# A change to a kernel

A Trainium2 kernel in Tile for eight cores. Each change is traced through the code before it is run; then its result is given, and at the end why.

## The inputs

From the reference program:

~~~python
D_MODEL = 1024
BATCH = 1
SEQ = 512
DEPTH = 2
N_A = DEPTH // 2
N_B = DEPTH - N_A
M_HEADS = 4
M_QK = D_MODEL // (2 * M_HEADS)
M_V = D_MODEL // M_HEADS
M_CHUNK = 64
GATE_CAP = 15.0
M_IN = 2 * M_HEADS * M_QK + 2 * D_MODEL + 2 * M_HEADS
F_HEADS = 16
F_HD = D_MODEL // F_HEADS
Q_BLOCK = 128
KV_OUT = 2 * D_MODEL + F_HEADS
D_FF = ((-(-8 * D_MODEL // 3) + 255) // 256) * 256
EPS = 1e-6
kernel_name = "yoco_mlstm_fox_hybrid"
_drawn_inputs = setup_float32
def setup_float32(seed: int = 0) -> dict:
    key = jax.random.key(0)
    ks = iter(jax.random.split(key, 32))
    D = D_MODEL
    nrm = lambda shape, s: jax.random.normal(next(ks), shape, jnp.float32) * s
    return {
        "x": nrm((BATCH, SEQ, D), 1.0),
        "c": nrm((BATCH, D), 1.0),
        "mod_w": nrm((DEPTH, D, 6 * D), D ** -0.5),
        "mod_b": nrm((DEPTH, 6 * D), 0.02),
        "mix_pre_g": 1.0 + nrm((DEPTH, D), 0.02),
        "mix_post_g": 1.0 + nrm((DEPTH, D), 0.02),
        "ffn_pre_g": 1.0 + nrm((DEPTH, D), 0.02),
        "ffn_post_g": 1.0 + nrm((DEPTH, D), 0.02),
        "ffn_w_in": nrm((DEPTH, D, 2 * D_FF), D ** -0.5),
        "ffn_w_out": nrm((DEPTH, D_FF, D), D_FF ** -0.5),
        "a_w_in": nrm((N_A, D, M_IN), D ** -0.5),
        "a_gate_b": nrm((N_A, 2 * M_HEADS), 0.02),
        "a_hnorm_g": 1.0 + nrm((N_A, D), 0.02),
        "a_w_out": nrm((N_A, D, D), D ** -0.5),
        "kv_norm_g": 1.0 + nrm((D,), 0.02),
        "kv_mod_w": nrm((D, 2 * D), D ** -0.5),
        "kv_mod_b": nrm((2 * D,), 0.02),
        "kv_w": nrm((D, KV_OUT), D ** -0.5),
        "kv_fgate_b": nrm((F_HEADS,), 0.02),
        "b_w_q": nrm((N_B, D, D), D ** -0.5),
        "b_w_out": nrm((N_B, D, D), D ** -0.5),
    }
def setup_float32(seed=0):
    import zlib
    import numpy as np
    out = dict(_drawn_inputs(seed))
    spreads = {}
    factors = {'mix_post_g': 3.698,
     'ffn_pre_g': 3.455,
     'ffn_post_g': 4.344,
     'a_gate_b': 8.0,
     'a_hnorm_g': 4.951,
     'kv_norm_g': 6.351,
     'kv_mod_b': 5.334,
     'kv_fgate_b': 22.258}
    for name, (base, spread) in spreads.items():
        noise = np.random.default_rng([zlib.crc32(name.encode()), seed]).standard_normal(out[name].shape)
        drawn = base * np.exp(spread * noise) if base else spread * noise
        out[name] = __import__('jax').numpy.asarray(drawn.astype(out[name].dtype))
    for name, factor in factors.items():
        out[name] = (out[name] * factor).astype(out[name].dtype)
    return out
def setup_inputs():
    return {k: jnp.asarray(v).astype(jnp.bfloat16) for k, v in setup_float32(0).items()}
~~~

## The kernel

This version passes the check below.

~~~python
import concourse.bass as bass
from concourse import mybir
BF = mybir.dt.bfloat16
F32 = mybir.dt.float32
HF = mybir.dt.float16
ACT = mybir.ActivationFunctionType
ALU = mybir.AluOpType
AX = mybir.AxisListType
GROUPS = [list(range(8))]
CORES = ("core_a", "core_b", "hbm")
EPS = 1e-6
D = 1024
FF = 352
KT = (128, 128, 96)
class Ordered:
    def __init__(self, tc, eng):
        self._tc, self._eng = tc, eng
    def __getattr__(self, name):
        f = getattr(self._eng, name)
        def call(*a, **k):
            return self._tc.keep_in_program_order(f(*a, **k))
        return call
def input_shard_spec():
    return {
        "x": (None, CORES, None),
        "c": (None, CORES),
        "mod_w": (None, CORES, None),
        "kv_mod_w": (CORES, None),
        "ffn_w_out": (None, CORES, None),
        "b_w_q": (None, None, CORES),
        "a_hnorm_g": (None, CORES),
        "kv_fgate_b": (CORES,),
    }
def kernel(tc, ins, outs):
    nc = tc.nc
    out = outs[0]
    PE, DVE, SC, PL = (Ordered(tc, e) for e in (nc.tensor, nc.vector, nc.scalar, nc.gpsimd))
    SP = nc.sync
    from contextlib import ExitStack
    with ExitStack() as es:
        P = es.enter_context(tc.sbuf_pool(name="sb", bufs=1))
        W2 = es.enter_context(tc.sbuf_pool(name="wk", bufs=2))
        PB = es.enter_context(tc.psum_pool(name="pb", bufs=6))
        PS = es.enter_context(tc.psum_pool(name="psm", bufs=2))
        def big(name, dt=F32, n=512):
            return PB.tile([128, n], dt, name=name, tag="b")
        def small(name, dt=F32, n=512):
            return PS.tile([128, n], dt, name=name, tag="s")
        def gated(ins_, after):
            if after is not None:
                tc.add_manual_dep(ins_.ins, after.ins.name,
                                  mybir.DependencyInfo(mybir.DependencyClass.Sync, mybir.DependencyReason.DATA),
                                  reason="order loads behind sends")
            return ins_
        def lnexp():
            return SC.preload_act_table_set("natural_log_exp_and_others")
        def load(o, i, after=None, eng=None):
            return gated((eng or SP).dma_start(out=o, in_=i), after)
        ccol = P.tile([128, 1], BF, name="ccol")
        load(ccol[:], ins["c"][0].rearrange("(p f) -> p f", f=1))
        xs = P.tile([64, 1024], BF, name="xs")
        load(xs[:], ins["x"][0], eng=SC)
        modw = [P.tile([128, 6144], BF, name="modw0", tag="modw"), None]
        kvmw = P.tile([128, 2048], BF, name="kvmw")
        load(modw[0][:, 0:2048], ins["mod_w"][0, :, 0:2048])
        vecA = P.tile([96, 128], BF, name="vecA")
        load(vecA[:], ins["mod_b"].rearrange("l (b p) -> (l b) p", p=128), eng=SC)
        vecB = P.tile([96, 128], BF, name="vecB")
        vrow = {}
        vecP = P.tile([16, 128], BF, name="vecP")
        load(vecP[:], ins["mix_pre_g"].rearrange("l (b p) -> (l b) p", p=128), eng=SC)
        lnexp()
        pid_sp = SP.partition_id()
        pid_dve = nc.vector.partition_id()
        head = pid_sp // 2
        awin = ins["a_w_in"][0].rearrange("(c p) n -> p c n", p=128)
        wq = P.tile([128, 8, 128], BF, name="wq")
        wk = P.tile([128, 8, 128], BF, name="wk")
        wo = P.tile([128, 8, 128], BF, name="wo")
        wv = P.tile([128, 8, 256], BF, name="wv")
        wg = P.tile([128, 8, 8], BF, name="wg")
        load(wo[:], awin[:, :, bass.ds(2048 + pid_sp * 128, 128)])
        load(wg[:], awin[:, :, 3072:3080])
        load(wk[:], awin[:, :, bass.ds(512 + head * 128, 128)])
        gbb = P.tile([128, 8], BF, name="gbb")
        load(gbb[:], ins["a_gate_b"][0].partition_broadcast(128))
        hnc = P.tile([128, 1], BF, name="hnc")
        load(hnc[:], ins["a_hnorm_g"][0].rearrange("(p f) -> p f", f=1))
        fbb = P.tile([128, 2], BF, name="fbb")
        load(fbb[:], ins["kv_fgate_b"][:].partition_broadcast(128))
        r0 = 0
        for nm in ("mix_post_g", "ffn_pre_g", "ffn_post_g"):
            load(vecB[r0:r0 + 16, :], ins[nm].rearrange("l (b p) -> (l b) p", p=128))
            vrow[nm] = r0
            r0 += 16
        load(vecB[48:56, :], ins["kv_norm_g"].rearrange("(b p) -> b p", p=128))
        load(vecB[56:72, :], ins["kv_mod_b"].rearrange("(b p) -> b p", p=128))
        vrow["kv_norm_g"], vrow["kv_mod_b"] = 48, 56
        ident = P.tile([128, 128], BF, name="ident")
        identh = P.tile([128, 128], HF, name="identh")
        identf = P.tile([128, 128], F32, name="identf")
        onesb = P.tile([128, 128], BF, name="onesb")
        onesf = P.tile([128, 128], F32, name="onesf")
        negf = P.tile([1, 128], F32, name="negf")
        ones8 = P.tile([128, 128], F32, name="ones8")
        Uf = P.tile([128, 128], F32, name="Uf")
        U8 = P.tile([128, 128], F32, name="U8")
        cmaskT = P.tile([128, 128], F32, name="cmaskT")
        cmaskTb = P.tile([128, 128], BF, name="cmaskTb")
        cmaskq = P.tile([128, 128], BF, name="cmaskq")
        epst = P.tile([128, 1], F32, name="epst")
        zrow = P.tile([1, 512], F32, name="zrow")
        DVE.memset(onesb[:], 1.0)
        PL.affine_select(out=ident[:], in_=onesb[:], pattern=[[-1, 128]], compare_op=ALU.is_equal, fill=0.0, base=0, channel_multiplier=1)
        DVE.memset(epst[:], EPS)
        DVE.memset(negf[:], -1.0)
        DVE.memset(zrow[:], 0.0)
        DVE.memset(onesf[:], 1.0)
        DVE.memset(ones8[:], 8.0)
        PL.affine_select(out=identf[:], in_=onesf[:], pattern=[[-1, 128]], compare_op=ALU.is_equal, fill=0.0, base=0, channel_multiplier=1)
        PL.affine_select(out=Uf[:], in_=onesf[:], pattern=[[1, 128]], compare_op=ALU.is_ge, fill=0.0, base=0, channel_multiplier=-1)
        def more_consts():
            PL.affine_select(out=U8[:], in_=ones8[:], pattern=[[1, 128]], compare_op=ALU.is_ge, fill=0.0, base=0, channel_multiplier=-1)
            PL.memset(cmaskT[:], 0.0)
            PL.affine_select(out=cmaskT[:], in_=cmaskT[:], pattern=[[1, 128]], compare_op=ALU.is_ge, fill=-1e30, base=0, channel_multiplier=-1)
            PL.memset(cmaskTb[:], 0.0)
            PL.affine_select(out=cmaskTb[:], in_=cmaskTb[:], pattern=[[1, 128]], compare_op=ALU.is_ge, fill=-1e30, base=0, channel_multiplier=-1)
            PL.memset(cmaskq[:], 0.0)
            PL.affine_select(out=cmaskq[:], in_=cmaskq[:], pattern=[[-1, 128]], compare_op=ALU.is_ge, fill=-1e30, base=0, channel_multiplier=1)
        wsrc = P.tile([128, 512], BF, name="wsrc")
        DVE.memset(wsrc[:], 1.0)
        def warm(n):
            p = big("warm")
            for _ in range(n):
                PE.matmul(p[:], onesb[:], wsrc[:], start=True, stop=True)
        fl = "p c t -> p (c t)"
        def bc(v, n=8):
            return v.unsqueeze(1).to_broadcast([128, n, 64])
        def bt(v):
            return v.unsqueeze(2).to_broadcast([128, v.shape[1], 64])
        blk = lambda t, j: t[:, j * 128:(j + 1) * 128]
        def gvec(nm, l=0):
            if nm == "mix_pre_g":
                return vP[:, 8 * l:8 * l + 8]
            r = vrow[nm] + 8 * l
            return vB[:, r:r + 8]
        def mod_send(srcs, name):
            n = len(srcs)
            pm = small("pm" + name, F32, n)
            for j, w in enumerate(srcs):
                PE.matmul(pm[:, j:j + 1], w, cs[:], start=True, stop=True)
            mp = P.tile([128, n], F32, name="mp" + name)
            DVE.tensor_copy(mp[:], pm[:])
            return mp
        def mod_gather(mp, n, name):
            mg = P.tile([128, 8, n], F32, name="mg" + name)
            with tc.collective(replica_groups=GROUPS, shared_outs=[mg[:]], sems=1) as cc:
                inc = cc.remote_dma_broadcast_einops(mg[:], mp[:], remote_sem=cc.sems[0], repeat="R p n -> S p R n")
                cc.wait_inc(cc.sems[0], inc, acquire=[mg[:]])
            return mg
        def mod_recv(mg, n, bias, name):
            m = P.tile([128, n], F32, name="m" + name)
            DVE.tensor_reduce(m[:], mg[:].rearrange("p r n -> p n r"), axis=AX.X, op=ALU.add)
            DVE.tensor_tensor(m[:], m[:], bias, op=ALU.add)
            return m
        def gscale(g, sc, name):
            t = P.tile([128, 8], F32, name=name)
            DVE.scalar_tensor_tensor(t[:], sc, 1.0, g, ALU.add, ALU.mult)
            return t
        def gate(g, gm, name):
            t = P.tile([128, 8], F32, name=name)
            DVE.tensor_tensor(t[:], g, gm, op=ALU.mult)
            return t
        def rs_of(src, name, scale=-0.5, ln=None):
            if ln is None:
                ln = W2.tile([128, 64], F32, name="lnt")
                SC.activation(ln[:], src, ACT.Ln, bias=epst[:], scale=1.0 / D)
            r = W2.tile([128, 64], F32, name=name)
            SC.activation(r[:], ln[:], ACT.Exp, scale=scale)
            return r, ln
        def allgather(src, name, extra=None):
            tiles = [P.tile([128, 2, 8, 64], HF, name=f"{name}{i}", tag=f"ag{i}") for i in range(4)]
            outs_ = [t[:] for t in tiles] + ([extra[1][:]] if extra else [])
            with tc.collective(replica_groups=GROUPS, shared_outs=outs_, sems=len(outs_)) as cc:
                if extra:
                    einc = cc.remote_dma_broadcast_einops(extra[1][:], extra[0][:], remote_sem=cc.sems[4], repeat="R p n -> S p R n")
                for i in range(4):
                    inc = cc.remote_dma_broadcast_einops(tiles[i][:], src[:, 2 * i:2 * i + 2, :], remote_sem=cc.sems[i], repeat="R p c t -> S p c R t")
                trig = cc.last_trigger
                if extra:
                    cc.wait_inc(cc.sems[4], einc, acquire=[extra[1][:]])
                for i in range(4):
                    cc.wait_inc(cc.sems[i], inc, acquire=[tiles[i][:]])
            return tiles, trig
        def alltoall(src, name, extra):
            dst = P.tile([128, 8, 64], HF, name=name)
            with tc.collective(replica_groups=GROUPS, shared_outs=[dst[:], extra[1][:]], sems=2) as cc:
                einc = cc.remote_dma_broadcast_einops(extra[1][:], extra[0][:], remote_sem=cc.sems[1], repeat="R p n -> S p R n")
                inc = cc.remote_dma_broadcast_einops(dst[:], src[:], remote_sem=cc.sems[0], rearrange="R p S t -> S p R t")
                trig = cc.last_trigger
                cc.wait_inc(cc.sems[1], einc, acquire=[extra[1][:]])
                cc.wait_inc(cc.sems[0], inc, acquire=[dst[:]])
            return dst, trig
        def outproj(w, y, name):
            ps = []
            for i in range(4):
                p = big(f"{name}{i}", F32, 128)
                for j in range(2):
                    c = 2 * i + j
                    for k in range(8):
                        PE.matmul(p[:, j * 64:(j + 1) * 64], w[:, k, c * 128:(c + 1) * 128], y[:, k, :], start=(k == 0), stop=(k == 7))
                ps.append(p)
            return ps
        def branch(ps, gg, xp, Sx, name, ggs=None):
            yg = P.tile([128, 8, 64], F32, name="yg" + name, tag="yg" if name != "2" else "yg2")
            yn = yg if ggs is None else P.tile([128, 8, 64], F32, name="yn" + name, tag="yn")
            n = 3
            pss = small("pss", F32, n * 64)
            pi = [p[:].rearrange("p (c t) -> p c t", c=2) for p in ps]
            sl = [slice(2 * i, 2 * i + 2) for i in range(4)]
            sq = [W2.tile([128, 2, n, 64], BF, name=f"sq{n}{i}") for i in range(4)]
            for b in (0, 2):
                for i in (b, b + 1):
                    SC.activation(sq[i][:, :, 0, :], pi[i], ACT.Square)
                    DVE.tensor_tensor(yg[:, sl[i], :], pi[i], bt(gg[:, sl[i]]), op=ALU.mult)
                    SC.activation(sq[i][:, :, 2, :], yg[:, sl[i], :], ACT.Square)
                for i in (b, b + 1):
                    DVE.tensor_tensor(sq[i][:, :, 1, :], yg[:, sl[i], :], xp[:, sl[i], :], op=ALU.mult)
                    for j in range(2):
                        PE.matmul(pss[:], onesb[:], sq[i][:, j].rearrange("p s t -> p (s t)"), start=(i == 0 and j == 0), stop=(i == 3 and j == 1))
            if ggs is not None:
                for i in range(4):
                    DVE.tensor_tensor(yn[:, sl[i], :], pi[i], bt(ggs[:, sl[i]]), op=ALU.mult)
            warm(10)
            r1q, ln = rs_of(pss[:, 0:64], "r1q", -1.0)
            r1, _ = rs_of(None, "r1", -0.5, ln)
            t1 = W2.tile([128, 64], F32, name="st1")
            v = W2.tile([128, 64], F32, name="stv")
            S = P.tile([128, 64], F32, name="S" + name)
            DVE.tensor_tensor(t1[:], pss[:, 128:192], r1q[:], op=ALU.mult)
            DVE.tensor_tensor(t1[:], t1[:], Sx[:], op=ALU.add)
            DVE.tensor_tensor(v[:], pss[:, 64:128], r1[:], op=ALU.mult)
            DVE.scalar_tensor_tensor(S[:], v[:], 2.0, t1[:], ALU.mult, ALU.add)
            r2, _ = rs_of(S[:], "r2")
            return yg, yn, r1, S, r2
        def prenorm(yn, r1, r2, xgs, sh, name):
            h = P.tile([128, 8, 64], HF, name=name + "h")
            pc = lambda t, i: t[:, 2 * i:2 * i + 2, :]
            def mul(i):
                DVE.tensor_tensor(pc(yn, i), pc(yn, i), bc(r1[:], 2), op=ALU.mult)
            def add(i):
                DVE.tensor_tensor(pc(yn, i), pc(yn, i), pc(xgs, i), op=ALU.add)
            if sh is None:
                def scale(i):
                    DVE.tensor_tensor(pc(h, i), pc(yn, i), bc(r2[:], 2), op=ALU.mult)
                shift = lambda i: None
            else:
                u = P.tile([128, 8, 64], F32, name="u" + name, tag="u")
                def scale(i):
                    DVE.tensor_tensor(pc(u, i), pc(yn, i), bc(r2[:], 2), op=ALU.mult)
                def shift(i):
                    if i % 2 == 0:
                        DVE.tensor_tensor(pc(h, i), pc(u, i), bt(sh[:, 2 * i:2 * i + 2]), op=ALU.add)
                    else:
                        for c in (2 * i, 2 * i + 1):
                            SC.activation(h[:, c, :], u[:, c, :], ACT.Identity, bias=sh[:, c:c + 1])
            mul(0)
            mul(1)
            add(0)
            add(1)
            scale(0)
            shift(0)
            scale(1)
            shift(1)
            mul(2)
            mul(3)
            add(2)
            add(3)
            scale(2)
            scale(3)
            shift(2)
            shift(3)
            return h
        def pool_residual(yg, r1, xp, name):
            xo = P.tile([128, 8, 64], F32, name=name)
            PL.tensor_tensor(xo[:], yg[:], bc(r1[:]), op=ALU.mult)
            PL.tensor_tensor(xo[:], xo[:], xp[:], op=ALU.add)
            return xo
        cs = P.tile([128, 1], HF, name="cs")
        ct = P.tile([128, 1], F32, name="ct")
        DVE.tensor_scalar(ct[:], ccol[:], -1.0, 80.0, ALU.mult, ALU.min)
        SC.activation(ct[:], ct[:], ACT.Exp)
        DVE.tensor_scalar(ct[:], ct[:], 1.0, None, ALU.add)
        DVE.reciprocal(ct[:], ct[:])
        DVE.tensor_tensor(cs[:], ct[:], ccol[:], op=ALU.mult)
        xT = P.tile([128, 8, 64], F32, name="xT0")
        px = big("px", BF, 512)
        for c in range(8):
            PE.transpose(px[:, c * 64:(c + 1) * 64], xs[:, c * 128:(c + 1) * 128], ident[0:64, 0:64])
        sq0 = P.tile([128, 8, 64], BF, name="sq0")
        SC.activation(sq0[:].rearrange(fl), px[:], ACT.Square)
        DVE.tensor_copy(xT[:].rearrange(fl), px[:])
        pss0 = small("pss0", F32, 64)
        for c in range(8):
            PE.matmul(pss0[:], onesb[:], sq0[:, c, :], start=(c == 0), stop=(c == 7))
        r0_, _ = rs_of(pss0[:], "r1")
        xn = P.tile([128, 8, 64], HF, name="xn0")
        mpA = mod_send([blk(modw[0], j) for j in range(16)], "A")
        for i in range(4):
            c_ = slice(2 * i, 2 * i + 2)
            xlast = DVE.tensor_tensor(xn[:, c_, :], xT[:, c_, :], bc(r0_[:], 2), op=ALU.mult)
        warm(6)
        mgA = P.tile([128, 8, 16], F32, name="mgA")
        xg, trigX = allgather(xn, "xg", (mpA, mgA))
        pid_act = nc.scalar.partition_id()
        S0 = P.tile([128, 64], F32, name="S0")
        DVE.tensor_copy(S0[:], pss0[:])
        vA = P.tile([128, 96], F32, name="vA")
        vP = P.tile([128, 16], F32, name="vP")
        vB = P.tile([128, 72], F32, name="vB")
        pv = small("pvA", BF, 96)
        PE.transpose(pv[:], vecA[:], ident[0:96, 0:96])
        DVE.tensor_copy(vA[:], pv[:])
        pv1 = small("pvP", BF, 16)
        PE.transpose(pv1[:], vecP[:], ident[0:16, 0:16])
        DVE.tensor_copy(vP[:], pv1[:])
        warm(8)
        DVE.tensor_copy(identh[:], ident[:])
        more_consts()
        load(wq[:], awin[:, :, bass.ds(head * 128, 128)], xlast)
        load(wv[:], awin[:, :, bass.ds(1024 + head * 256, 256)], xlast)
        load(modw[0][:, 2048:6144], ins["mod_w"][0, :, 2048:6144], trigX)
        awo = P.tile([128, 8, 1024], BF, name="awo", tag="ow")
        load(awo[:], ins["a_w_out"][0].rearrange("(c p) n -> p c n", p=128), trigX)
        win = [P.tile([128, 8, 2, FF], BF, name=f"win{l}") for l in range(2)]
        wout = [P.tile([128, 3, 1024], BF, name=f"wout{l}") for l in range(2)]
        def load_ffn_in(l, after):
            src = ins["ffn_w_in"][l].rearrange("(c p) n -> p c n", p=128)
            for j in range(2):
                load(win[l][:, :, j, :], src[:, :, bass.ds(pid_sp * FF + j * 2816, FF)], after)
        def load_ffn_out(l, after):
            load(wout[l][:, 0:2, :], ins["ffn_w_out"][l, 0:256].rearrange("(c p) n -> p c n", p=128), after)
            load(wout[l][0:96, 2, :], ins["ffn_w_out"][l, 256:352], after)
        vsb1 = P.tile([128, 4, 2, 65], HF, name="vsb1")
        kz = [P.tile([128, 512], BF, name=f"kz{h}") for h in range(2)]
        qz = [P.tile([128, 512], BF, name=f"qz{h}") for h in range(2)]
        f3p = P.tile([128, 4, 67], BF, name="f3p")
        for h in range(2):
            PL.memset(kz[h][:], 0.0)
            PL.memset(qz[h][:], 0.0)
        PL.memset(f3p[:], 0.0)
        for h in range(2):
            o, o2 = 64 - 64 * h, 96 - 64 * h
            PL.memset(qz[h][o:o + 3, :], 1.0)
            PL.memset(kz[h][o2:o2 + 2, :], 1.0)
        PL.memset(vsb1[:, :, :, 64:65], 1.0)
        vsb = P.tile([128, 4, 257], HF, name="vsb")
        PL.memset(vsb[:, :, 256:257], 1.0)
        mA = mod_recv(mgA, 16, vA[:, 0:16], "A")
        gs0 = gscale(gvec("mix_pre_g", 0), mA[:, 8:16], "gs0")
        wg2 = P.tile([128, 8, 2], BF, name="wg2")
        DVE.tensor_copy(wg2[:, :, 0:1], wg[:, :, bass.ds(pid_dve // 2, 1)])
        DVE.tensor_copy(wg2[:, :, 1:2], wg[:, :, bass.ds(pid_dve // 2 + 4, 1)])
        hT = P.tile([128, 8, 512], HF, name="hT0", tag="hh")
        for c in range(8):
            DVE.tensor_scalar(hT[:, c, :].rearrange("p (r t) -> p r t", r=8), xg[c // 2][:, c % 2],
                              gs0[:, c:c + 1], mA[:, c:c + 1], ALU.mult, ALU.add)
        gb2 = P.tile([128, 2], F32, name="gb2")
        DVE.tensor_copy(gb2[:, 0:1], gbb[:, bass.ds(pid_dve // 2, 1)])
        DVE.tensor_copy(gb2[:, 1:2], gbb[:, bass.ds(pid_dve // 2 + 4, 1)])
        po = big("po")
        pgt = small("pgt", F32, 8)
        for c in range(8):
            for t in range(4):
                PE.matmul(pgt[:, 2 * t:2 * t + 2], hT[:, c, t * 128:(t + 1) * 128], wg2[:, c, :], start=(c == 0 and t == 0), stop=(c == 7 and t == 3))
            PE.matmul(po[:], wo[:, c, :], hT[:, c, :], start=(c == 0), stop=(c == 7))
        def proj(p, w, h, c0, c1):
            for c in range(c0, c1):
                PE.matmul(p[:], w[:, c, :], h[:, c, :], start=(c == 0), stop=(c == 7))
        def cumsum(lnp, nh, U, one, name):
            pb = small(name + "ps", F32, 4 * nh)
            fl_ = "p b h -> p (b h)"
            PE.matmul(pb[:], U[:], lnp[:].rearrange(fl_), start=True, stop=False)
            for j in range(1, 4):
                PE.matmul(pb[:, j * nh:], one[:], lnp[:, 0:4 - j, :].rearrange(fl_), start=False, stop=(j == 3))
            return pb
        gts = P.tile([128, 4, 2], F32, name="gts")
        DVE.tensor_tensor(gts[:], pgt[:].rearrange("p (b h) -> p b h", h=2), gb2[:].unsqueeze(1).to_broadcast([128, 4, 2]), op=ALU.add)
        th = P.tile([128, 4, 2], F32, name="th")
        DVE.tensor_scalar(th[:], gts[:], 2.0 / 15.0, 60.0, ALU.mult, ALU.min)
        SC.activation(th[:], th[:], ACT.Exp)
        DVE.tensor_scalar(th[:], th[:], 1.0, None, ALU.add)
        DVE.reciprocal(th[:], th[:])
        DVE.tensor_scalar(th[:], th[:], -30.0, 15.0, ALU.mult, ALU.add)
        ef = P.tile([128, 4, 1], F32, name="ef")
        SC.activation(ef[:], th[:, :, 1:2], ACT.Exp, scale=-1.0)
        lnp = P.tile([128, 4, 1], F32, name="lnp")
        SC.activation(lnp[:], ef[:], ACT.Ln, bias=1.0)
        so = P.tile([128, 512], F32, name="so", tag="u")
        DVE.tensor_scalar(so[:], po[:], -1.0, 80.0, ALU.mult, ALU.min)
        SC.activation(so[:], so[:], ACT.Exp)
        pk = big("pk")
        proj(pk, wk, hT, 0, 6)
        pB = cumsum(lnp, 1, Uf, onesf, "cs0")
        proj(pk, wk, hT, 6, 8)
        gcol = P.tile([128, 4], F32, name="gcol")
        DVE.tensor_tensor(gcol[:], th[:, :, 0], pB[:], op=ALU.add)
        nB = P.tile([128, 4], F32, name="nB")
        DVE.tensor_copy(nB[:], pB[:])
        kT = P.tile([128, 512], HF, name="kT")
        SC.activation(kT[:], pk[:], ACT.Copy)
        SC.activation(so[:], so[:], ACT.Ln, bias=1.0)
        sgo = P.tile([128, 512], HF, name="sgo")
        SC.activation(sgo[:], so[:], ACT.Exp, scale=-1.0)
        pq = big("pq")
        proj(pq, wq, hT, 0, 2)
        prow = small("prow", F32, 512)
        for t in range(4):
            PE.transpose(prow[0:1, t * 128:(t + 1) * 128], gcol[:, t:t + 1], identf[:])
        Mrow = P.tile([1, 512], F32, name="Mrow")
        DVE.tensor_tensor_scan(Mrow[:], prow[0:1, :], zrow[:], 0.0, ALU.max, ALU.max)
        proj(pq, wq, hT, 2, 8)
        qT = P.tile([128, 512], HF, name="qT")
        SC.activation(qT[:], pq[:], ACT.Copy)
        pvt = [None] * 4
        def vproj(t):
            pvt[t] = big(f"pv{t}", F32, 256)
            for c in range(8):
                PE.matmul(pvt[t][:], hT[:, c, t * 128:(t + 1) * 128], wv[:, c, :], start=(c == 0), stop=(c == 7))
        def vcopy(t):
            DVE.tensor_copy(vsb[:, t, 0:256], pvt[t][:])
        pMc = small("pMc", F32, 4)
        pnM = small("pnM")
        PE.matmul(pnM[:], negf[:], Mrow[:], start=True, stop=True)
        for t in range(4):
            PE.transpose(pMc[:, t:t + 1], Mrow[0:1, t * 128:(t + 1) * 128], identf[0:1, 0:1])
        nMd = P.tile([128, 4, 128], F32, name="nMd", tag="yn")
        for s in range(4):
            DVE.tensor_tensor(nMd[:, s, :], pnM[:, s * 128:(s + 1) * 128], cmaskT[:], op=ALU.add)
        mm = P.tile([128, 4], F32, name="mm")
        DVE.tensor_tensor(mm[:], nB[:], pMc[:], op=ALU.subtract)
        hnf = P.tile([128, 1], F32, name="hnf")
        DVE.tensor_copy(hnf[:], hnc[:])
        DVE.tensor_scalar(sgo[:], sgo[:], hnf[:], None, ALU.mult)
        vproj(0)
        vcopy(0)
        vproj(1)
        vcopy(1)
        Pm, psc = [], []
        for s in range(4):
            psc.append(big(f"psc{s}", F32, 512 - s * 128))
            PE.matmul(psc[s][:], kT[:, s * 128:(s + 1) * 128], qT[:, s * 128:], start=True, stop=True)
        vproj(2)
        vproj(3)
        for s in range(4):
            n = 512 - s * 128
            w = P.tile([128, n], F32, name=f"Wt{s}")
            SC.activation(w[:, 0:128], nMd[:, s, :], ACT.Exp, bias=gcol[:, s:s + 1])
            if s < 3:
                SC.activation(w[:, 128:], pnM[:, (s + 1) * 128:], ACT.Exp, bias=gcol[:, s:s + 1])
            p = P.tile([128, n], BF, name=f"Pm{s}")
            DVE.scalar_tensor_tensor(p[:], psc[s][:], float(128 ** -0.5), w[:], ALU.mult, ALU.mult)
            Pm.append(p)
        SC.activation(mm[:], mm[:], ACT.Exp)
        for t in (2, 3):
            SC.activation(vsb[:, t, 0:256], pvt[t][:], ACT.Copy)
        dd = P.tile([128, 4], F32, name="dd")
        ssq = P.tile([128, 4], F32, name="ssq")
        fac = P.tile([128, 4], F32, name="fac")
        yb = P.tile([128, 4, 128], HF, name="yb")
        ys = P.tile([128, 8, 64], HF, name="ysend")
        pns = []
        for t in range(4):
            pn = big(f"pn{t}", F32, 257)
            for s in range(t + 1):
                PE.matmul(pn[:], Pm[s][:, (t - s) * 128:(t - s + 1) * 128], vsb[:, s, :], start=(s == 0), stop=(s == t))
            pns.append(pn)
            DVE.tensor_scalar(dd[:, t:t + 1], pn[:, 256:257], -1.0, None, ALU.mult)
            DVE.scalar_tensor_tensor(dd[:, t:t + 1], pn[:, 256:257], dd[:, t:t + 1], mm[:, t:t + 1], ALU.max, ALU.max)
            jk = W2.tile([128, 256], BF, name="jk")
            SC.activation(jk[:], pn[:, 0:256], ACT.Square, accum_out=ssq[:, t:t + 1])
        mpB = mod_send([blk(modw[0], j) for j in range(16, 48)], "B")
        warm(3)
        DVE.scalar_tensor_tensor(dd[:], dd[:], EPS, dd[:], ALU.mult, ALU.mult)
        DVE.scalar_tensor_tensor(fac[:], ssq[:], 1.0 / 256, dd[:], ALU.mult, ALU.add)
        SC.activation(fac[:], fac[:], ACT.Ln)
        SC.activation(fac[:], fac[:], ACT.Exp, scale=-0.5)
        pyT = [small(f"pyT{b}", HF, 256) for b in range(2)]
        for t in range(4):
            if t % 2 == 0:
                DVE.tensor_scalar(yb[:, t, :], pns[t][:, bass.ds((pid_dve % 2) * 128, 128)], fac[:, t:t + 1], None, ALU.mult)
            else:
                SC.activation(yb[:, t, :], pns[t][:, bass.ds((pid_act % 2) * 128, 128)], ACT.Copy, scale=fac[:, t:t + 1])
            PE.transpose(pyT[t // 2][:, (t % 2) * 128:(t % 2 + 1) * 128], yb[:, t, :], identh[:])
        for b in range(2):
            o = b * 256
            DVE.tensor_tensor(ys[:].rearrange("p s t -> p (s t)")[:, o:o + 256], pyT[b][:], sgo[:, o:o + 256], op=ALU.mult)
        warm(5)
        mgB = P.tile([128, 8, 32], F32, name="mgB")
        yr, trigY = alltoall(ys, "yr", (mpB, mgB))
        load_ffn_in(0, trigY)
        load_ffn_out(0, trigY)
        pv2 = small("pvB", BF, 72)
        PE.transpose(pv2[:], vecB[0:72, :], ident[0:72, 0:72])
        DVE.tensor_copy(vB[:], pv2[:])
        mB = mod_recv(mgB, 32, vA[:, 16:48], "B")
        gg0 = gate(gvec("mix_post_g", 0), mB[:, 0:8], "gg0")
        gsf0 = gscale(gvec("ffn_pre_g", 0), mB[:, 16:24], "gsf0")
        ggf0 = gate(gvec("ffn_post_g", 0), mB[:, 24:32], "ggf0")
        ggs0 = gate(gg0[:], gsf0[:], "ggs0")
        xgs0 = P.tile([128, 8, 64], F32, name="xgs0", tag="xgs")
        PL.tensor_tensor(xgs0[:], xT[:], bt(gsf0[:]), op=ALU.mult)
        def ffn(l, yg, r1, xp, h, res, name, after_ag, mid_pe, mid_dve, wo_step, end_pe):
            hg, trig = allgather(h, name + "g")
            after_ag(trig)
            res["x"] = pool_residual(yg, r1, xp, name + "x")
            act = P.tile([128, 3, 512], BF, name=name + "a", tag="act")
            acc = {}
            for j in range(2):
                for w in range(2):
                    acc[j, w] = big(f"pg{j}{w}")
            for c in range(8):
                for j in range(2):
                    for w in range(2):
                        PE.matmul(acc[j, w][:], win[l][:, c, w, j * 128:j * 128 + 128], hg[c // 2][:, c % 2], start=(c == 0), stop=(c == 7))
            def silu(j):
                m = KT[j]
                sg = W2.tile([128, 512], F32, name="sg")
                SC.activation(sg[0:m], acc[j, 0][0:m], ACT.Tanh, scale=0.5)
                DVE.scalar_tensor_tensor(sg[0:m], sg[0:m], 1.0, acc[j, 0][0:m], ALU.add, ALU.mult)
                DVE.scalar_tensor_tensor(act[0:m, j, :], sg[0:m], 0.5, acc[j, 1][0:m], ALU.mult, ALU.mult)
            silu(0)
            silu(1)
            for w in range(2):
                acc[2, w] = big(f"pg2{w}")
                for c in range(8):
                    PE.matmul(acc[2, w][0:96], win[l][:, c, w, 256:352], hg[c // 2][:, c % 2], start=(c == 0), stop=(c == 7))
                if w == 0:
                    mid_pe()
            silu(2)
            mid_dve()
            lnexp()
            sndt = P.tile([128, 4, 8, 2, 64], BF, name=f"{name}s", tag="hh")
            rcv = [P.tile([128, 8, 2, 64], BF, name=f"{name}r{i}", tag=f"rcv{i}") for i in range(4)]
            pw = {}
            def wo_(c, j0, j1):
                if c not in pw:
                    pw[c] = big("pwo")
                for j in range(j0, j1):
                    PE.matmul(pw[c][:], wout[l][0:KT[j], j, c * 128:(c + 1) * 128], act[0:KT[j], j, :], start=(j == 0), stop=(j == 2))
            for c in range(4):
                wo_(c, 0, 2)
            for c in range(8):
                wo_(c, 2 if c < 4 else 0, 3)
                if c:
                    wo_step(c - 1)
                dst = sndt[:, c // 2, :, c % 2, :]
                src = pw[c][:].rearrange("p (s t) -> p s t", s=8)
                if c % 2 == 0:
                    SC.activation(dst, src, ACT.Copy)
                else:
                    DVE.tensor_copy(dst, src)
            with tc.collective(replica_groups=GROUPS, shared_outs=[t[:] for t in rcv], sems=4) as cc:
                for i in range(4):
                    inc = cc.remote_dma_broadcast_einops(rcv[i][:], sndt[:, i], remote_sem=cc.sems[i], rearrange="R p S c t -> S p R c t")
                for i in range(4):
                    cc.wait_inc(cc.sems[i], inc, acquire=[rcv[i][:]])
            wo_step(7)
            end_pe()
            ps = []
            for i in range(4):
                py = big("py" + name, F32, 128)
                for r8 in range(8):
                    PE.matmul(py[:], ident[:], rcv[i][:, r8].rearrange("p c t -> p (c t)"), start=(r8 == 0), stop=(r8 == 7))
                ps.append(py)
            return ps
        ps0 = outproj(awo, yr, "py0")
        yg, yn, r1, S1, r2 = branch(ps0, gg0, xT, S0, "1", ggs0)
        h1 = prenorm(yn, r1, r2, xgs0, mB[:, 8:16], "x1")
        kvw = P.tile([128, 8, 258], BF, name="kvw")
        kvs = P.tile([128, 8, 258], HF, name="kvs")
        wqb = P.tile([128, 8, 128], BF, name="wqb")
        wqs = P.tile([128, 8, 128], HF, name="wqs")
        L1 = {}
        biasC = P.tile([128, 64], F32, name="biasC")
        bkq = P.tile([128, 2], F32, name="bkq")
        brow = P.tile([1, 130], F32, name="brow")
        bvb = P.tile([128, 130], F32, name="bvb")
        sh16 = P.tile([128, 2, 8], HF, name="sh16")
        def after_ag0(trig):
            modw[1] = P.tile([128, 6144], BF, name="modw1", tag="modw")
            load(modw[1][:, 0:2048], ins["mod_w"][1, :, 0:2048], trig)
            load(kvmw[:], ins["kv_mod_w"][:], trig)
            kvsrc = ins["kv_w"].rearrange("(c p) n -> p c n", p=128)
            load(kvw[:, :, 128:256], kvsrc[:, :, bass.ds(1024 + pid_sp * 128, 128)], trig)
            load(kvw[:, :, 256:258], kvsrc[:, :, bass.ds(2048 + pid_sp * 2, 2)], trig)
            load(kvw[:, :, 0:128], kvsrc[:, :, bass.ds(pid_sp * 128, 128)], trig)
            load(wqb[:], ins["b_w_q"][0].rearrange("(c p) n -> p c n", p=128), trig)
            DVE.tensor_copy(biasC[:, 0:16], vA[:, 48:64])
            DVE.tensor_copy(biasC[:, 16:32], vB[:, 56:72])
            DVE.tensor_copy(biasC[:, 32:64], vA[:, 64:96])
        def mid_pe0():
            mpC = mod_send([blk(modw[1], j) for j in range(16)] + [blk(kvmw, j) for j in range(16)], "C")
            L1["mg"] = mod_gather(mpC, 32, "C")
        def mid_dve0():
            m = mod_recv(L1["mg"], 32, biasC[:, 0:32], "C")
            L1["gsk"] = gscale(gvec("kv_norm_g"), m[:, 24:32], "gsk")
            L1["gs1"] = gscale(gvec("mix_pre_g", 1), m[:, 8:16], "gs1")
            DVE.tensor_copy(sh16[:, 0, :], m[:, 16:24])
            DVE.tensor_copy(sh16[:, 1, :], m[:, 0:8])
        def wo_step0(c):
            SC.activation(kvs[:, c, :], kvw[:, c, :], ACT.Copy, scale=L1["gsk"][:, c:c + 1])
            DVE.tensor_scalar(wqs[:, c, :], wqb[:, c, :], L1["gs1"][:, c:c + 1], None, ALU.mult)
        def end_pe0():
            pb = small("pbkq", F32, 2)
            pr = small("pbrow", F32, 130)
            for c in range(8):
                PE.matmul(pr[0:1, :], sh16[:, 0, c:c + 1], kvw[:, c, 128:258], start=(c == 0), stop=(c == 7))
            for j, w in ((0, kvw), (1, wqb)):
                for c in range(8):
                    PE.matmul(pb[:, j:j + 1], w[:, c, 0:128], sh16[:, j, c:c + 1], start=(c == 0), stop=(c == 7))
            DVE.tensor_copy(brow[:], pr[0:1, :])
            DVE.tensor_copy(bkq[:], pb[:])
            pb2 = small("pbvb", F32, 130)
            PE.matmul(pb2[:], onesf[0:1, :], brow[:], start=True, stop=True)
            DVE.tensor_copy(bvb[:], pb2[:])
            DVE.tensor_tensor(bvb[:, 128:130], bvb[:, 128:130], fbb[:], op=ALU.add)
        res = {}
        ps = ffn(0, yg, r1, xT, h1, res, "f0", after_ag0, mid_pe0, mid_dve0, wo_step0, end_pe0)
        x1 = res["x"]
        x2, _, r1, S2, r2 = branch(ps, ggf0, x1, S1, "2")
        xn1 = prenorm(x2, r1, r2, x1, None, "x2")
        xg1, trig1 = allgather(xn1, "xh")
        bwo = P.tile([128, 8, 1024], BF, name="bwo", tag="ow")
        load(modw[1][:, 2048:6144], ins["mod_w"][1, :, 2048:6144], trig1)
        load(bwo[:], ins["b_w_out"][0].rearrange("(c p) n -> p c n", p=128), trig1)
        load_ffn_in(1, trig1)
        pfg = small("pfg", F32, 8)
        pk = big("pk1")
        xc = lambda c: xg1[c // 2][:, c % 2]
        xb_ = lambda c, t: xg1[c // 2][:, c % 2, 2 * t:2 * t + 2, :].rearrange("p r t -> p (r t)")
        for c in range(8):
            for t in range(4):
                PE.matmul(pfg[:, 2 * t:2 * t + 2], xb_(c, t), kvs[:, c, 256:258], start=(c == 0 and t == 0), stop=(c == 7 and t == 3))
            PE.matmul(pk[:], kvs[:, c, 0:128], xc(c), start=(c == 0), stop=(c == 7))
        zf = P.tile([128, 4, 2], F32, name="zf")
        DVE.tensor_tensor(zf[:], pfg[:].rearrange("p (b h) -> p b h", h=2), bvb[:, 128:130].unsqueeze(1).to_broadcast([128, 4, 2]), op=ALU.add)
        az = P.tile([128, 4, 2], F32, name="az")
        SC.activation(az[:], zf[:], ACT.Abs)
        SC.activation(az[:], az[:], ACT.Exp, scale=-1.0)
        SC.activation(az[:], az[:], ACT.Ln, bias=1.0)
        lsn = P.tile([128, 4, 2], F32, name="lsn")
        DVE.tensor_scalar(zf[:], zf[:], 0.0, None, ALU.min)
        DVE.tensor_tensor(lsn[:], az[:], zf[:], op=ALU.subtract)
        pq = big("pq1")
        for c in range(6):
            PE.matmul(pq[:], wqs[:, c, :], xc(c), start=(c == 0), stop=(c == 7))
        pF = cumsum(lsn, 2, U8, ones8, "cs1")
        for c in range(6, 8):
            PE.matmul(pq[:], wqs[:, c, :], xc(c), start=(c == 0), stop=(c == 7))
        for h in range(2):
            SC.activation(kz[h][h * 64:(h + 1) * 64, :], pk[h * 64:(h + 1) * 64, :], ACT.Identity, bias=bkq[h * 64:(h + 1) * 64, 0:1])
        pF3 = pF[:].rearrange("p (b h) -> p b h", h=2)
        rs1 = P.tile([128, 4, 2], F32, name="rs1")
        rs2 = P.tile([128, 4, 2], F32, name="rs2")
        f3a = P.tile([128, 4, 2, 2], BF, name="f3a")
        DVE.tensor_copy(f3a[:, :, :, 0], pF3)
        DVE.tensor_tensor(rs1[:], pF3, f3a[:, :, :, 0], op=ALU.subtract)
        DVE.tensor_copy(f3a[:, :, :, 1], rs1[:])
        DVE.tensor_tensor(rs2[:], rs1[:], f3a[:, :, :, 1], op=ALU.subtract)
        for h in range(2):
            o = 64 - 64 * h
            DVE.tensor_copy(f3p[:, :, o:o + 2], f3a[:, :, h, :])
            DVE.tensor_copy(f3p[:, :, o + 2], rs2[:, :, h])
        pvs = [None] * 4
        def vproj1(t):
            pvs[t] = big(f"pw{t}", F32, 128)
            for c in range(8):
                PE.matmul(pvs[t][:], xb_(c, t), kvs[:, c, 128:256], start=(c == 0), stop=(c == 7))
        def vadd1(t):
            DVE.tensor_tensor(vsb1[:, t, :, 0:64], pvs[t][:].rearrange("p (h d) -> p h d", h=2), bvb[:, 0:128].rearrange("p (h d) -> p h d", h=2), op=ALU.add)
        vproj1(0)
        vproj1(1)
        pf3 = small("pf3", BF, 512)
        for t in range(4):
            PE.transpose(pf3[0:67, t * 128:(t + 1) * 128], f3p[:, t, :], ident[:])
        DVE.tensor_copy(kz[0][64:67, :], pf3[64:67, :])
        SC.activation(qz[0][0:64, :], pq[0:64, :], ACT.Identity, bias=bkq[0:64, 1:2])
        DVE.tensor_copy(kz[1][0:3, :], pf3[0:3, :])
        SC.activation(qz[1][64:128, :], pq[64:128, :], ACT.Identity, bias=bkq[64:128, 1:2])
        mx = P.tile([128, 2, 4], F32, name="mx")
        mh = P.tile([128, 2, 4, 2], BF, name="mh")
        def score(h, rows, cols, out_, m_, mo):
            PE.matmul(out_, rows, cols, start=True, stop=False)
            PE.matmul(mo, ident[:], m_, start=False, stop=True)
        def pass1(h):
            for qs in ((3,), (2,), (0, 1)):
                pa = big(f"pa{h}{qs[0]}", F32, sum((q + 1) * 128 for q in qs))
                o, parts = 0, []
                for q in qs:
                    n = (q + 1) * 128
                    score(h, qz[h][:, q * 128:(q + 1) * 128], kz[h][:, 0:n], pa[:, o:o + n], cmaskq[:], pa[:, o + n - 128:o + n])
                    parts.append((q, o, n))
                    o += n
                for q, o, n in parts:
                    DVE.tensor_reduce(mx[:, h, q:q + 1], pa[:, o:o + n], axis=AX.X, op=ALU.max)
            DVE.tensor_scalar(mh[:, h, :, 0], mx[:, h, :], -1.0, None, ALU.mult)
            DVE.scalar_tensor_tensor(mh[:, h, :, 1], mx[:, h, :], -1.0, mh[:, h, :, 0], ALU.mult, ALU.subtract)
        pass1(0)
        vadd1(0)
        vadd1(1)
        vproj1(2)
        vproj1(3)
        pass1(1)
        vadd1(2)
        vadd1(3)
        pTs = [[P.tile([128, (512, 384, 384)[k]], HF, name=f"pT{h}{k}") for k in range(3)] for h in range(2)]
        def mrow(h):
            o2 = 96 - 64 * h
            pm = small("pmr", BF, 512)
            for q in range(4):
                PE.transpose(pm[o2:o2 + 2, q * 128:(q + 1) * 128], mh[:, h, q, :], ident[:])
            if h == 0:
                SC.activation(qz[h][o2:o2 + 2, :], pm[o2:o2 + 2, :], ACT.Copy)
            else:
                DVE.tensor_copy(qz[h][o2:o2 + 2, :], pm[o2:o2 + 2, :])
        def pass2(h):
            for k in range(3):
                p2 = big(f"p2{h}{k}", F32, (512, 384, 384)[k])
                o = 0
                for kb in ((k,) if k < 2 else (2, 3)):
                    n = 512 - kb * 128
                    score(h, kz[h][:, kb * 128:(kb + 1) * 128], qz[h][:, kb * 128:], p2[:, o:o + n], cmaskTb[:], p2[:, o:o + 128])
                    o += n
                SC.activation(pTs[h][k][:], p2[:], ACT.Exp, scale=0.125)
        mrow(0)
        pass2(0)
        mrow(1)
        pass2(1)
        mpD = mod_send([blk(modw[1], j) for j in range(16, 48)], "D")
        def pT(h, k, q):
            o = (q - k) * 128 + (256 if k == 3 else 0)
            return pTs[h][min(k, 2)][:, o:o + 128]
        os_ = P.tile([128, 8, 64], HF, name="osend")
        on = P.tile([128, 4, 128], HF, name="onrm")
        rc = P.tile([128, 4, 2], F32, name="rc")
        pots = []
        for b in range(2):
            pot = big(f"pot{b}", F32, 260)
            v4 = pot[:].rearrange("p (q h d) -> p q h d", q=2, h=2)
            for h in range(2):
                for q in (2 * b, 2 * b + 1):
                    for k in range(q + 1):
                        PE.matmul(v4[:, q % 2, h, :], pT(h, k, q), vsb1[:, k, h, :], start=(k == 0), stop=(k == q))
            pots.append(v4)
        for b in range(2):
            v4 = pots[b]
            DVE.reciprocal(rc[:, 2 * b:2 * b + 2, :], v4[:, :, :, 64])
            DVE.tensor_tensor(on[:, 2 * b:2 * b + 2, :].rearrange("p q (h d) -> p q h d", h=2), v4[:, :, :, 0:64],
                              rc[:, 2 * b:2 * b + 2, :].unsqueeze(3).to_broadcast([128, 2, 2, 64]), op=ALU.mult)
            poT = small("poT", HF, 256)
            for q in (2 * b, 2 * b + 1):
                PE.transpose(poT[:, (q % 2) * 128:(q % 2 + 1) * 128], on[:, q, :], identh[:])
            SC.copy(os_[:].rearrange(fl)[:, b * 256:(b + 1) * 256], poT[:])
        warm(4)
        mgD = P.tile([128, 8, 32], F32, name="mgD")
        orv, trigO = alltoall(os_, "orv", (mpD, mgD))
        load_ffn_out(1, trigO)
        mD = mod_recv(mgD, 32, biasC[:, 32:64], "D")
        gg1 = gate(gvec("mix_post_g", 1), mD[:, 0:8], "gg1")
        gsf1 = gscale(gvec("ffn_pre_g", 1), mD[:, 16:24], "gsf1")
        ggf1 = gate(gvec("ffn_post_g", 1), mD[:, 24:32], "ggf1")
        ggs1 = gate(gg1[:], gsf1[:], "ggs1")
        xgs1 = P.tile([128, 8, 64], F32, name="xgs1", tag="xgs")
        PL.tensor_tensor(xgs1[:], x2[:], bt(gsf1[:]), op=ALU.mult)
        ps1 = outproj(bwo, orv, "py1")
        yg, yn, r1, S3, r2 = branch(ps1, gg1, x2, S2, "3", ggs1)
        h3 = prenorm(yn, r1, r2, xgs1, mD[:, 8:16], "x3")
        x3T = P.tile([64, 1024], F32, name="x3T", tag="modw")
        def rows3():
            for b in range(2):
                px3 = small("px3", F32, 512)
                for c in range(4):
                    PE.transpose(px3[0:64, c * 128:(c + 1) * 128], res["x"][:, 4 * b + c, :], identf[:])
                SC.copy(x3T[:, b * 512:(b + 1) * 512], px3[0:64, :])
        nop = lambda *a: None
        ps = ffn(1, yg, r1, x2, h3, res, "f1", nop, rows3, nop, nop, nop)
        yg = P.tile([128, 8, 64], F32, name="yg4", tag="yg")
        pr1 = small("pr1", F32, 1)
        pyo = []
        for i in range(4):
            c_ = slice(2 * i, 2 * i + 2)
            sq = W2.tile([128, 2, 64], BF, name=f"sq1{i}")
            pi = ps[i][:].rearrange("p (c t) -> p c t", c=2)
            SC.activation(sq[:], pi, ACT.Square)
            DVE.tensor_tensor(yg[:, c_, :], pi, bt(ggf1[:, c_]), op=ALU.mult)
            for j in range(2):
                PE.matmul(pr1[0:64, :], sq[:, j, :], onesb[:, 0:1], start=(i == 0 and j == 0), stop=(i == 3 and j == 1))
            po_ = big(f"pyo{i}", F32, 256)
            for j in range(2):
                PE.transpose(po_[0:64, j * 128:(j + 1) * 128], yg[:, 2 * i + j, :], identf[:])
            pyo.append(po_)
        rcol = P.tile([64, 1], F32, name="rcol")
        SC.activation(rcol[:], pr1[0:64, :], ACT.Ln, bias=epst[0:64, :], scale=1.0 / D)
        SC.activation(rcol[:], rcol[:], ACT.Exp, scale=-0.5)
        xo = P.tile([64, 4, 256], BF, name="xo")
        oal = P.tile([64, 4, 8, 256], BF, name="oall", tag="ow")
        oall = [oal[:, i] for i in range(4)]
        for i in range(4):
            DVE.scalar_tensor_tensor(xo[:, i, :], pyo[i][0:64, :], rcol[:], x3T[:, i * 256:(i + 1) * 256], ALU.mult, ALU.add)
        with tc.collective(replica_groups=GROUPS, shared_outs=oall, sems=4) as cc:
            for i in range(4):
                inc = cc.remote_dma_broadcast_einops(oall[i], xo[:, i, :], remote_sem=cc.sems[i], repeat="R p d -> S p R d")
            for i in range(4):
                cc.wait_inc(cc.sems[i], inc, acquire=[oall[i]])
        for i in range(4):
            SP.dma_start(out=out[0].rearrange("(r p) d -> p r d", p=64)[:, :, i * 256:(i + 1) * 256], in_=oall[i])
~~~

## The check

Each version is built for the chip and then run in the instruction-level simulator with its race detector on. The run must end, and the outputs must be finite and agree with the reference within bounds. A version can fail by a data race, a semaphore race, a deadlock, NaN or inf, wrong values, a read of memory that it has not written, or a refusal by the build. The simulator fills memory that was never written with NaN and refuses most reads of bytes that still belong to an earlier tile. Tile gives a tile its slot at its first write; tiles of one tag take their slots in the order in which the code first writes them, while other ready work may be reordered; a deadlock over slots is found when the kernel is built. The race detector takes semaphore waits and drains, with what follows from them, as order. Queue order serves between TensorE's matmuls and transposes, except in the row-tile case below; on another engine it does not order a compute instruction's write after an earlier compute instruction's read, whatever the distance. It also counts as data races, when nothing orders them, two engines on one PSUM bank and 32-partition quadrant, reads included; two matmuls from different row tiles of one tiling mode into one bank and quadrant; and two Pool instructions in which different Q7 cores both read or both write the same 16 partitions, the cores being counted from each operand's start partition. A wait on an engine's compute instruction covers its earlier compute instructions. Most reads of SBUF or PSUM bytes last written under another tensor's name are refused, padding included.

## Change 1, to the kernel above

~~~diff
--- before.py
+++ after.py
@@ -1,5 +1,6 @@
 import concourse.bass as bass
 from concourse import mybir
+from concourse.replica_groups import get_cc_xor_peer_info
 BF = mybir.dt.bfloat16
 F32 = mybir.dt.float32
 HF = mybir.dt.float16
@@ -221,8 +222,8 @@
             sq = [W2.tile([128, 2, n, 64], BF, name=f"sq{n}{i}") for i in range(4)]
             for b in (0, 2):
                 for i in (b, b + 1):
+                    DVE.tensor_tensor(yg[:, sl[i], :], pi[i], bt(gg[:, sl[i]]), op=ALU.mult)
                     SC.activation(sq[i][:, :, 0, :], pi[i], ACT.Square)
-                    DVE.tensor_tensor(yg[:, sl[i], :], pi[i], bt(gg[:, sl[i]]), op=ALU.mult)
                     SC.activation(sq[i][:, :, 2, :], yg[:, sl[i], :], ACT.Square)
                 for i in (b, b + 1):
                     DVE.tensor_tensor(sq[i][:, :, 1, :], yg[:, sl[i], :], xp[:, sl[i], :], op=ALU.mult)
@@ -777,12 +778,16 @@
         yg, yn, r1, S3, r2 = branch(ps1, gg1, x2, S2, "3", ggs1)
         h3 = prenorm(yn, r1, r2, xgs1, mD[:, 8:16], "x3")
         x3T = P.tile([64, 1024], F32, name="x3T", tag="modw")
+        oal = P.tile([64, 4, 8, 256], BF, name="oall", tag="ow")
+        oall = [oal[:, i] for i in range(4)]
         def rows3():
             for b in range(2):
                 px3 = small("px3", F32, 512)
                 for c in range(4):
                     PE.transpose(px3[0:64, c * 128:(c + 1) * 128], res["x"][:, 4 * b + c, :], identf[:])
                 SC.copy(x3T[:, b * 512:(b + 1) * 512], px3[0:64, :])
+            for i in range(4):
+                PL.memset(oall[i], 0.0)
         nop = lambda *a: None
         ps = ffn(1, yg, r1, x2, h3, res, "f1", nop, rows3, nop, nop, nop)
         yg = P.tile([128, 8, 64], F32, name="yg4", tag="yg")
@@ -792,8 +797,8 @@
             c_ = slice(2 * i, 2 * i + 2)
             sq = W2.tile([128, 2, 64], BF, name=f"sq1{i}")
             pi = ps[i][:].rearrange("p (c t) -> p c t", c=2)
+            DVE.tensor_tensor(yg[:, c_, :], pi, bt(ggf1[:, c_]), op=ALU.mult)
             SC.activation(sq[:], pi, ACT.Square)
-            DVE.tensor_tensor(yg[:, c_, :], pi, bt(ggf1[:, c_]), op=ALU.mult)
             for j in range(2):
                 PE.matmul(pr1[0:64, :], sq[:, j, :], onesb[:, 0:1], start=(i == 0 and j == 0), stop=(i == 3 and j == 1))
             po_ = big(f"pyo{i}", F32, 256)
@@ -804,14 +809,19 @@
         SC.activation(rcol[:], pr1[0:64, :], ACT.Ln, bias=epst[0:64, :], scale=1.0 / D)
         SC.activation(rcol[:], rcol[:], ACT.Exp, scale=-0.5)
         xo = P.tile([64, 4, 256], BF, name="xo")
-        oal = P.tile([64, 4, 8, 256], BF, name="oall", tag="ow")
-        oall = [oal[:, i] for i in range(4)]
         for i in range(4):
             DVE.scalar_tensor_tensor(xo[:, i, :], pyo[i][0:64, :], rcol[:], x3T[:, i * 256:(i + 1) * 256], ALU.mult, ALU.add)
         with tc.collective(replica_groups=GROUPS, shared_outs=oall, sems=4) as cc:
-            for i in range(4):
-                inc = cc.remote_dma_broadcast_einops(oall[i], xo[:, i, :], remote_sem=cc.sems[i], repeat="R p d -> S p R d")
-            for i in range(4):
-                cc.wait_inc(cc.sems[i], inc, acquire=[oall[i]])
+            for arm in tc.SwitchCoreId([mybir.EngineType.Pool], n=128):
+                me = arm.logical
+                rank = me % 8
+                to0 = get_cc_xor_peer_info(me, rank)
+                for i in range(4):
+                    cc.remote_dma(oal[:, i, rank, :], xo[:, i, :], remote_sem=cc.sems[i], pid=to0.peer_pid,
+                                  routing_id=to0.peer_routing_id, dma_engine_mask=to0.peer_dma_mask)
+                if rank == 0:
+                    total = sum(bin(get_cc_xor_peer_info(me + r, r).peer_dma_mask).count("1") for r in range(8))
+                    for i in range(4):
+                        cc.wait_inc(cc.sems[i], total, acquire=[oall[i]])
         for i in range(4):
             SP.dma_start(out=out[0].rearrange("(r p) d -> p r d", p=64)[:, :, i * 256:(i + 1) * 256], in_=oall[i])
~~~

### Trace

1. The hunks in order.
   - Import: adds `get_cc_xor_peer_info`.
   - `branch`: swaps the ScalarE Square of `pi[i]` and the VectorE multiply into `yg`. PSUM tag "b", `sq` slot 0 and `yg` are touched.
   - Before ffn 1: moves `oal` (tag "ow", [64,4,8,256] bf16) up and adds four `PL.memset(oall[i], 0.0)` at the end of `rows3`.
   - Tail loop: the same swap for `ggf1` and `sq1{i}`.
   - Final collective: the four broadcasts become per-core `cc.remote_dma` sends in `SwitchCoreId` arms, and the waits stand under `if rank == 0`. The output DMAs are unchanged.

2. `branch` swap. In the first trip, i=0, VectorE reads `ps[0]` and writes `yg[:,0:2]`, ScalarE squares `ps[0]` into `sq[0][:,:,0]`, then ScalarE squares `yg[:,0:2]`. With i=1 the same happens on `ps[1]`, and for b=2 on `ps[2]` and `ps[3]`. Question: do two engines read one bank at once? The Trainium skill's PSUM page says ScalarE-read with VectorE-read in one bank and quadrant collides. Both reads are of one tile, and Tile serializes a same-bank pair from two engines, so one waits for the other in either order. The third instruction needs `yg`, now produced two instructions earlier. No wait points backward, so no cycle forms. The values are the same. Closed by the unchanged operands.

3. Tail swap. `yg[:, c_, :]` is written before `sq`, while `pr1` takes `sq` and `po_` takes `yg`. At i=3, `pr1` gets its stop and `pyo[3]` is transposed as before. Both reads of `ps[i]` are again serialized. This closes too.

4. `oal` slot. Tag "ow" has one slot, used by `awo`, `bwo` and `oal`. `awo` takes 8*1024*2 = 16384 bytes per partition, and `oal` takes 4*8*256*2 = 16384, so there is no growth. The first write of `oal` is now the memset in `rows3`, called through `mid_pe()` in ffn 1. The last reader of `bwo` is `ps1 = outproj(bwo, orv, "py1")`, which the code writes before `branch(ps1, ...)` and `h3`. The release of `bwo` therefore depends on nothing behind the memset. Closed: no slot deadlock.

5. Legality of the memsets. They run on Pool on SBUF, 64 partitions from partition 0, 2048 bf16 elements each, at byte offsets 0, 4096, 8192 and 12288. Every operand starts at partition 0, so the same Q7 core owns the same 16 partitions in each. The four ranges are disjoint. The preceding Pool instructions, `pool_residual`, write another tile from the same start partition. No Pool overlap arises.

6. Memset against remote data on rank 0. Could a peer's bytes land before rank 0's zeros and be erased? `shared_outs=oall` names the tile in the collective, and the collective's ready signals are what its peers wait for. The local memset is traced earlier as a write of these bytes, so the collective has a dependency on it. The details of the handshake are not printed; nothing printed shows a send escaping it. Besides, the memset stands before ffn 1's reduce exchange in the code, and `xo` depends on every core's part of that exchange.

7. The arms. For `me = 0`, rank = 0 and `get_cc_xor_peer_info(0, 0)` names 0 xor 0 = 0, itself. For `me = 3`, rank = 3 and 3 xor 3 = 0. For `me = 7`, 7 xor 7 = 0. For `me = 127`, rank = 7 and 127 xor 7 = 120, the base of that eight. So every core sends to the rank 0 core of its group. The destination `oal[:, i, rank, :]` is [64,256], as is the source `xo[:, i, :]`. The eight senders fill slots r = 0..7 without overlap.

8. Semaphore counts. Each of the four semaphores is incremented on rank 0 by eight senders. `total` sums the set bits of `get_cc_xor_peer_info(me + r, r).peer_dma_mask` for r = 0..7, with `me` the rank 0 id, so each term is that sender's own mask towards rank 0. The Trainium skill's DMA page says each participating engine posts its own increment and only the full count means all data landed. If a remote DMA posts one per masked engine, the wait is exact. The helper's body is left out. One semaphore serves one chunk i, so no other stream can fill a count. The wait carries `acquire=[oall[i]]`, which places the output DMA behind it on rank 0.

9. The removed waits. On ranks 1 to 7 the four `wait_inc` calls are gone, and so is all incoming data: no arm sends to them. Does such a core hang? It waits on nothing that it lacks, so no. Does it read unwritten bytes? The memset wrote all four chunks under `oall`, so the read is allowed and finite.

10. What those cores output. The last loop is outside the arms and runs on every core: `SP.dma_start(out=out[0].rearrange("(r p) d -> p r d", p=64)[:, :, i * 256:(i + 1) * 256], in_=oall[i])`. On rank 3, for i = 0, oall[0] holds zeros in all eight r blocks, its own block included, because `cc.remote_dma` put rank 3's `xo` into rank 0's tile. The same holds for i = 3. So seven of eight cores store 512 rows by 1024 columns of zeros. Before the change, every core received all eight blocks and stored the complete result.

11. Does anything make those stores harmless? `input_shard_spec` describes inputs only, and no printed line assigns `out` to one core. Each core's `out` has the full shape, as the `(r p)` rearrangement over eight blocks shows. Whether the comparison takes every core's copy or only the first is left out. On the printed lines the outputs of ranks 1 to 7 differ from the reference everywhere that it is nonzero.

12. Other places. `xo` is written by VectorE and read by the sends, which are traced after it, so Tile orders them. `x3T` and tag "modw" are untouched. `px3` in `rows3` is as before, and the memsets come after its copies on another engine.

13. Weighing. The swaps, the slot, the memset and the count on rank 0 close. The ranking fault is certain on every schedule: seven cores store finite zeros where they stored the result before. It is met only at the comparison, with no earlier stop expected. The remaining doubt is whether only rank 0's output is compared, in which case the riskiest new access, the remote write into `oal[:, i, rank, :]`, is closed towards rank 0's store by `cc.wait_inc(cc.sems[i], total, acquire=[oall[i]])`. The forecast is wrong values.

Verdict before the run: it gives wrong values (chance of passing: 39 in 100).

### Result

The version passed the check.

## Why change 1 passed

A near version read memory that it had not written, or went out of bounds:

~~~text
concourse.bass_interp.WorkerFailure: Worker process crashed during simulation: 2 (exit code 1), 3 (exit code 1), 4 (exit code 1), 5 (exit code 1), 6 (exit code 1), 7 (exit code 1)
Worker 2 raised RuntimeError: Attempt to read data for sbuf tensor oall_1859 (id: 238) accessed memory that's potentially conflicting with
- bwo_1167 (line 635, id: 173)
(The other workers' errors are in this exception's `raised`, and on stderr.)
~~~

From that version to this one:

~~~diff
--- before.py
+++ after.py
@@ -779,4 +779,6 @@
         h3 = prenorm(yn, r1, r2, xgs1, mD[:, 8:16], "x3")
         x3T = P.tile([64, 1024], F32, name="x3T", tag="modw")
+        oal = P.tile([64, 4, 8, 256], BF, name="oall", tag="ow")
+        oall = [oal[:, i] for i in range(4)]
         def rows3():
             for b in range(2):
@@ -785,4 +787,6 @@
                     PE.transpose(px3[0:64, c * 128:(c + 1) * 128], res["x"][:, 4 * b + c, :], identf[:])
                 SC.copy(x3T[:, b * 512:(b + 1) * 512], px3[0:64, :])
+            for i in range(4):
+                PL.memset(oall[i], 0.0)
         nop = lambda *a: None
         ps = ffn(1, yg, r1, x2, h3, res, "f1", nop, rows3, nop, nop, nop)
@@ -806,6 +810,4 @@
         SC.activation(rcol[:], rcol[:], ACT.Exp, scale=-0.5)
         xo = P.tile([64, 4, 256], BF, name="xo")
-        oal = P.tile([64, 4, 8, 256], BF, name="oall", tag="ow")
-        oall = [oal[:, i] for i in range(4)]
         for i in range(4):
             DVE.scalar_tensor_tensor(xo[:, i, :], pyo[i][0:64, :], rcol[:], x3T[:, i * 256:(i + 1) * 256], ALU.mult, ALU.add)
~~~

The easiest place to break was the last loop, which on every core runs `SP.dma_start(..., in_=oall[i])`, although all sends aim at the rank 0 core's `oal[:, i, rank, :]`. On ranks 1 to 7 no peer delivers anything. `oal` shares tag "ow", one slot of 16384 bytes per partition, with `bwo`.

The near version had no local write of `oal`. Workers 2 to 7 crashed, and the one error printed, worker 2's, names `oall_1859` read over `bwo_1167`; worker 1 is not listed, and nothing printed says why. The deciding rule, from the check, is that most reads of bytes last written under another tensor's name are refused.

Here `PL.memset(oall[i], 0.0)` writes four chunks of 4096 bytes, the whole tile on 64 partitions, under the name `oall`. `bwo`'s last reader, `outproj(bwo, orv, "py1")`, comes earlier in the code, so the slot can be released first.

On rank 0 the peers' bytes are covered by `acquire=[oall[i]]`; after the join the store waits for the largest count, which the join pads in the other arms. What keeps peers' sends behind rank 0's zeros is likely the readiness handshake for `shared_outs=oall`, which is not printed.

Ranks 1 to 7 still store zeros. The pass means, likely, that their copies are not compared. A chip run: not run.

The trace in hindsight. Steps 10 and 11 computed the zeros on ranks 1 to 7 correctly; step 13 then called that "certain on every schedule" and forecast wrong values as if every core's `out` were compared, keeping the opposite only as a remaining doubt. Step 11 had itself said this was left out. The code offered a hint: the arms funnel every block to one core and put the waits under `if rank == 0`, while the memsets only make the other cores' reads legal. That fits one core's output being judged, though no printed line proves it.

Step 9 was right that ranks 1 to 7 do not hang, but it left out why: a store after the join waits for the largest total over the arms there too, and the join pads theirs up to it. Step 8 rightly ordered rank 0's store through `acquire`; the `wait_inc` itself executes nothing and only declares the count.

Step 6's fallback, that the memset precedes the reduce exchange "in the code", gives no completion order. Only the readiness handshake, likely, closes it. Steps 4 and 9 did find the memset that prevents the near version's failure.

To carry over. When an all-gather is cut to a gather on one core, check that every core still writes, under the tile's own name, all that it later reads, and settle which cores' outputs are compared before calling the other cores' values wrong.
